# A change to a kernel

A Trainium2 kernel in raw Bass. Each change is traced through the code before it is run; then its result is given, and at the end why.

## The inputs

From the reference program:

~~~python
D_MODEL = 1024
BATCH = 1
SEQ = 512
DEPTH = 1
N_META = 16
BLOCK = 128
MLA_HEADS = 8
QK_NOPE = 64
QK_ROPE = 32
V_HEAD = 64
Q_LORA = 256
KV_LORA = 128
ROPE_THETA = 10000.0
MLA_WIDTH = MLA_HEADS * V_HEAD
CONV_CH = 512
CONV_K = 31
CONV_WIDTH = CONV_CH
MIX_WIDTH = MLA_WIDTH + CONV_WIDTH
IN_COLS = 2 * CONV_CH + Q_LORA + KV_LORA + QK_ROPE
N_KEYS = 128
N_EXPERTS = N_KEYS * N_KEYS
PEER_HEADS = 8
PEER_DK = 128
PEER_DK_HALF = PEER_DK // 2
PEER_TOPK = 16
PEER_CHUNK = 128
NORM_EPS = 1e-6
DEPTH_2 = 2
N_A_LAYERS = DEPTH_2 // 2
N_B_LAYERS = DEPTH_2 - N_A_LAYERS
CONV_WIDTH_2 = 3
FFN_HIDDEN = -(-8 * D_MODEL // (3 * 256)) * 256
N_HEADS = 16
N_KV_GROUPS = 4
HEADS_PER_GROUP = N_HEADS // N_KV_GROUPS
HEAD_DIM = 64
L_CMP = 32
D_CMP = 16
L_SLC = 64
N_SEL = 16
WINDOW = 512
CMP_HIDDEN = 256
Q_BLOCK = 64
N_KV_SETS = 6
RMS_EPS = 1e-5
NEG_INF = -1e30
FORCE_BONUS = 1e4
_drawn_inputs = setup_inputs
def setup_inputs(seed=0):
    out = dict(first_inputs(seed))
    for name, value in second_inputs(seed + 1).items():
        if name != "x":
            out[name + "_2"] = value
    return out
def setup_inputs(seed=0):
    import zlib
    import numpy as np
    out = dict(_drawn_inputs(seed))
    spreads = {}
    factors = {'g_q': 3.397,
     'b_conv_ln': 3.054,
     'g_out_attn': 3.25,
     'g_out_conv': 3.24,
     'g_ffn_norm': 7.147,
     'kv_norm_2': 8.0,
     'cmp_pe_k_2': 22.827,
     'cmp_pe_v_2': 60.604,
     'b_norm_2': 8.0,
     'f_norm_2': 3.506}
    for name, (base, spread) in spreads.items():
        noise = np.random.default_rng([zlib.crc32(name.encode()), seed]).standard_normal(out[name].shape)
        drawn = base * np.exp(spread * noise) if base else spread * noise
        out[name] = __import__('jax').numpy.asarray(drawn.astype(out[name].dtype))
    for name, factor in factors.items():
        out[name] = (out[name] * factor).astype(out[name].dtype)
    return out
~~~

## The kernel

This version passes the check below. Parts that the changes do not touch are left out, as marked.

~~~python
from contextlib import ExitStack
import numpy as np
import concourse.bass as bass
from concourse import mybir
F32 = mybir.dt.float32
F32R = mybir.dt.float32r
F16 = mybir.dt.float16
U32 = mybir.dt.uint32
ALU = mybir.AluOpType
ACT = mybir.ActivationFunctionType
AX = mybir.AxisListType.X
P = 128
D = 1024
DT = D // P
SEQ = 512
# ... lines 16 to 41 left out
HD = 64
# ... lines 43 to 71 left out
class Count:
# ... lines 73 to 77 left out
    def wait(self):
        self.eng.wait_ge(self.sem, self.n)
    def link(self, ins):
        self.step(ins)
        self.wait()
# ... lines 83 to 147 left out
class Feed:
    SLOTS = 3
    def __init__(self, nc, ctx, sb, parts):
        self.at = nc.sbuf_base
        self.buf = sb("w", [P, self.SLOTS, D])
        self.hi = sb("w_hi", [P, self.SLOTS, D], F32R)
        self.lo = sb("w_lo", [P, self.SLOTS, D], F32R)
# ... lines 155 to 212 left out
class SplitLinear:
    def __init__(self, st, slots, tiles, part, name="lin"):
        self.slots, self.tiles, self.ring = slots, tiles, part
        assert part.count >= len(tiles)
# ... lines 217 to 226 left out
    def run(self, pe, only=None):
        for n, x in enumerate(self.tiles):
# ... lines 229 to 249 left out
            for i, k in enumerate(x["ks"]):
# ... lines 251 to 253 left out
                for half, pair in enumerate(x["rhs"](k)):
                    mm = product(pe, self.slots[s][:, half, 0:pair[0].shape[-1]], (whi[:, c], wlo[:, c]), pair,
# ... lines 256 to 271 left out
class Split:
    def __init__(self, hi, lo):
        self.hi, self.lo = hi, lo
    def pair(self, *at):
        return self.hi[at], self.lo[at]
    def write_hi(self, dve, at, src):
        return dve.tensor_copy(self.hi[at], src)
    def write_lo(self, dve, at, src):
        return dve.tensor_tensor(self.lo[at], src, self.hi[at].bitcast(F32), ALU.subtract)
    def write_all(self, dve, own, src, n, there):
        for k in range(n + 1):
            if k:
                own.wait()
            if k < n:
                own.step(self.write_hi(dve, (slice(None), k), src[:, k, :]))
            if k:
                self.write_lo(dve, (slice(None), k - 1), src[:, k - 1, :]).then_inc(there, 1)
# ... lines 289 to 293 left out
class Norm:
# ... lines 295 to 350 left out
    def scale(self, dve, own, src, gain, split, out):
# ... lines 352 to 357 left out
        to, at = split
        for j in range(self.n + 2):
# ... lines 360 to 366 left out
            own.wait()
            if j >= 2:
                dve.nop().then_inc(out, 1)
# ... lines 370 to 407 left out
        self.after = like
# ... lines 409 to 457 left out
class Conv:
# ... lines 459 to 464 left out
    def run(self, dve, own, m, there=CT):
        for _ in range(m):
# ... lines 467 to 469 left out
            c = left[sum(self.taps) % len(left)]
# ... lines 471 to 488 left out
def front(kit, out):
    nc, t = kit.nc, kit.t
    with Stage(kit, "front") as st:
# ... lines 492 to 499 left out
        cqn = Split(st.sb("cq_hi", [P, 2, SEQ], F32R), st.sb("cq_lo", [P, 2, SEQ], F32R))
# ... lines 501 to 538 left out
        with nc.Block() as block:
# ... lines 540 to 555 left out
            def _(pe):
                def keys(c):
# ... lines 558 to 563 left out
                    for half in range(2):
                        mm = pe.matmul(ps[:, 6 + half, 0:HT], wkv[:, c * P:(c + 1) * P],
                                       ckv[:, half * HT:(half + 1) * HT], start=True, stop=True)
# ... lines 567 to 588 left out
            def _(act):
# ... lines 590 to 593 left out
                for key in order:
# ... lines 595 to 609 left out
                    elif kind == "q" and c < 2:
# ... lines 611 to 616 left out
                        act.nop().then_inc(free, 1)
# ... lines 618 to 622 left out
                    for what, c in beside.get(key, ()):
                        if what == "kv":
# ... lines 625 to 630 left out
                            act.nop().then_inc(kv_free, 1)
# ... lines 632 to 643 left out
            def _(dve):
                own = Count(dve, own_sem)
                dve.wait_ge(gains_in, 16)
                for j in range(DT + 1):
                    if j:
                        own.wait()
# ... lines 650 to 661 left out
                for key in order:
                    kind, c = key
                    if kind == "ckv":
# ... lines 665 to 667 left out
                        dve.nop().then_inc(free, 1)
                    elif kind == "cq":
# ... lines 670 to 672 left out
                        dve.nop().then_inc(free, 1)
# ... lines 674 to 677 left out
                    elif kind == "b":
# ... lines 679 to 685 left out
                        dve.nop().then_inc(free, 1)
                        if c == 0:
                            qn.variance(dve)
                    elif kind == "a":
# ... lines 690 to 693 left out
                        dve.nop().then_inc(free, 1)
# ... lines 695 to 701 left out
                    elif kind == "krope":
# ... lines 703 to 707 left out
                        own.wait()
                        dve.nop().then_inc(free, 1)
                        own.link(dve.tensor_tensor(rot[0:ROPE, 0, :], rot[0:ROPE, 0, :], rot[0:ROPE, 1, :], ALU.add))
                        dve.tensor_tensor(kr[:, :], rot[0:ROPE, 0, :], mix.rs[0:ROPE, :], ALU.mult).then_inc(kr_done, 1)
                    elif kind == "q" and c >= 2:
# ... lines 713 to 718 left out
                        own.wait()
                        dve.nop().then_inc(free, 1)
# ... lines 721 to 724 left out
                        own.wait()
                    if key in TAPS:
                        conv.run(dve, own, TAPS[key], there)
                own.wait()
class Attention:
    def __init__(self, st, items, s_slots, pt_slots, o_slots, pcols, flush, lag=2):
        self.items, self.st = items, st
# ... lines 732 to 737 left out
        n = len(items)
# ... lines 739 to 744 left out
        for i, it in enumerate(items):
            self.last[it["bank"]] = i
    def on_pe(self, pe, between=None):
        it, s, n_items = self.items, self.s, len(self.items)
# ... lines 749 to 782 left out
    def on_act(self, act, between=None):
        it, s, n_items = self.items, self.s, len(self.items)
        for n in range(n_items + self.lag + 1):
# ... lines 786 to 818 left out
            for b, i in self.last.items():
# ... lines 820 to 825 left out
    def on_dve(self, dve, between=None):
        it, s, n_items = self.items, self.s, len(self.items)
        own = Count(dve, s["steps"])
# ... lines 829 to 851 left out
def mla(kit, io):
    nc = kit.nc
    with Stage(kit, "mla") as st:
# ... lines 855 to 857 left out
        items = []
        off = 512 - NMETA
        for hp in range(HEADS // 2):
            for j in range(ST):
                for h in (2 * hp, 2 * hp + 1):
                    keys = (j + 1) * P
                    items.append(dict(
# ... lines 865 to 871 left out
        at = Attention(st, items, [flat[:, 0:1024], flat[:, 1024:2048]], [flat[:, 2048:2048 + 640]],
# ... lines 873 to 888 left out
        per_step = -(-(CK * CT - sum(conv.taps)) // conv_steps)
        first = conv_steps + 1
        with nc.Block() as block:
# ... lines 892 to 910 left out
                pool.tensor_tensor(io["attn_sum"][:, :], io["attn_sum"][:, :], squares[:, 2, :], ALU.add).then_inc(rows_added, 1)
                pool.wait_ge(rows_added, 2)
            @block.scalar
            def _(act):
                def square(row):
                    act.wait_ge(at.s["flushed"], row + 1)
                    act.activation(squares[:, row, :], attn[:, row, :], ACT.Square).then_inc(rows_squared, 1)
                def silu():
                    for c in range(CT):
                        act.wait_ge(ln.out, c + 1)
                        act.activation(acc[:, c, :], acc[:, c, :], ACT.Silu, bias=kit.gain("b_conv_ln", c),
                                       scale=kit.gain("g_conv_ln", c)).then_inc(silu_done, 1)
                    cn.squares(act)
                steps = {first + 2: lambda: ln.squares(act), first + 6: lambda: ln.take_root(act), first + 8: silu,
                         first + 12: lambda: cn.take_root(act)}
                for row in range(CT - 1):
                    steps[8 * row + 7 + at.lag + 3] = lambda row=row: square(row)
                at.on_act(act, lambda n: steps[n]() if n in steps else None)
            @block.vector
            def _(dve):
                own, taps = Count(dve, own_sem), Count(dve, conv_sem)
                conv.new_stage()
                def centre():
                    dve.wait_ge(ln_sum, 1)
                    own.link(dve.tensor_scalar(mu[:, :], ps[:, 6, :], 1.0 / CC, None, ALU.mult))
                    for c in range(CT):
                        dve.tensor_tensor(acc[:, c, :], acc[:, c, :], mu[:, :], ALU.subtract).then_inc(centred, 1)
                    dve.wait_ge(centred, CT)
                def factor():
                    dve.wait_ge(cn.root, 1)
                    own.link(dve.reciprocal(cn.rs, cn.rs))
                steps = {first + 1: centre, first + 3: lambda: ln.sum_on_dve(dve), first + 5: lambda: ln.variance(dve),
                         first + 7: lambda: ln.finish(dve, own), first + 9: lambda: cn.sum_on_dve(dve),
                         first + 11: lambda: cn.variance(dve), first + 13: factor,
                         first + 14: lambda: cn.scale(dve, own, cn.src, cn.gain, None, cn.out)}
                def between(n):
                    if n < conv_steps:
                        conv.run(dve, taps, per_step)
                    if n == conv_steps:
                        taps.wait()
                        for c in range(1, CT):
                            if c > 1:
                                dve.wait_ge(conv_done, c - 1)
                            dve.tensor_tensor(total[:, :], total[:, :] if c > 1 else acc[:, 0, :], acc[:, c, :], ALU.add)\
                               .then_inc(conv_done, 1)
                    if n in steps:
                        steps[n]()
                at.on_dve(dve, between)
HB = 8
# ... lines 960 to 972 stand in the diff
    U0, V0 = 2 * DT, 2 * DT + NK
    with Stage(kit, "peer") as st:
        ps = st.banks()
        xn, idx4, gate4 = io["xn"], io["idx"], io["gate"]
        base = nc.sbuf_base
        slab = st.sb("slab", [P, 54816 // 4])
        def at(name, off, shape, dt=F32):
            return nc.alloc_sbuf_tensor_at(f"peer_{name}", shape, dt, offset=base + off)
        keys = at("keys", 0, [P, PH, NK])
        qT = at("qT", 4096, [P, PH, SEQ])
        sc = at("scores", 20480, [P, NS, NK])
        rest = at("rest", 28672, [P, NS, NK])
        sv = at("sv", 36864, [P, PH, 2, TOPK])
        si = at("si", 37888, [P, NS, TOPK], U32)
        sif = at("sif", 38912, [P, 2, TOPK, PH], F16)
        cand = at("cand", 39424, [P, PH, NCAND])
        tops = at("tops", 43008, [P, PH, TOPK])
        sel = at("sel", 43520, [P, PH, TOPK], U32)
        ab = at("ab", 39424, [P, 4, PH * TOPK], U32)
        abf = at("abf", 46080, [P, 4, PH * TOPK])
        second = at("second", 48128, [P, PH * TOPK])
        ab16 = at("ab16", 48640, [P, 2, TOPK, PH], F16)
        three = at("three", 49152, [P, 3, PH * TOPK])
        tot = at("tot", 50688, [P, PH])
        places = at("places", 50720, [P, TOPK, TOPK * PH], F16)
        left = rest[:, :, :].rearrange("p (h a) n -> p h (a n)", a=2)[:, :, 0:NCAND]
# ... lines 999 to 1010 stand in the diff
                               mine=at(f"chosen_here{g}", small, [P, 2, n], U32),
                               fold=at(f"fold{g}", small + 8 * n, [P, n])))
# ... lines 1013 to 1019 stand in the diff
        mix = Split(nc.alloc_sbuf_tensor_at("peer_mix_hi", [P, 2 * CT, SEQ], F32R, offset=shared),
                    nc.alloc_sbuf_tensor_at("peer_mix_lo", [P, 2 * CT, SEQ], F32R, offset=shared + 2 * CT * SEQ * 4))
        G_at = shared + 2 * NK * QB * 4
        G = nc.alloc_sbuf_tensor_at("peer_gathered", [P, ROWS, D], F32, offset=G_at)
        rows = nc.alloc_sbuf_tensor_at("peer_token_rows", [P, D], F32, offset=G_at)
        chosen = nc.alloc_sbuf_tensor_at("peer_chosen", [P, 2, PH * TOPK], U32, offset=G_at + 4 * D)
        for g, x in enumerate(groups):
            x["acc"] = nc.alloc_sbuf_tensor_at(f"peer_gather_sum{g}", [P, D], F32, offset=shared + g * D * 4)
        an_bufs = (at("an_sq", 4096, [P, 2, SEQ]), at("an_rs", 8192, [P, SEQ]), io["attn_sum"])
        otmp = at("o_tmp", 12288, [P, 2, SEQ])
        Gs = nc.alloc_sbuf_tensor_at("peer_gates_out", [P, 2, NK, QB], F32, offset=shared)
        O2 = nc.alloc_sbuf_tensor_at("peer_second_hot", [P, 2, HB, NK], F16, offset=io["mixT_at"])
        O1 = nc.alloc_sbuf_tensor_at("peer_first_hot", [P, 2, 2, HB, NK], F16, offset=io["mixT_at"] + 2 * HB * NK * 2)
        iota = st.sb("iota", [P, NK], F16)
        Ao = st.sb("act_out", [P, AS, SEQ])
        groups[0]["row"] = nc.alloc_sbuf_tensor_at("peer_row_here0", [P, D], F32, offset=io["mixT_at"] + 12288)
        for g, x in enumerate(groups[1:]):
            x["row"] = st.sb(f"row_here{g + 1}", [P, D])
        total = nc.alloc_sbuf_tensor_at("peer_fn_total", [P, SEQ], F32, offset=io["mixT_at"] + 12288)
        ntmp = nc.alloc_sbuf_tensor_at("peer_fn_tmp", [P, 2, SEQ], F32, offset=io["mixT_at"])
        a_dram = nc.dram_tensor("peer_act", (NK * P, DTOK), F32, kind="Internal").ap()
        g_dram = nc.dram_tensor("peer_gate", (NK // QUAD * P, DTOK * QUAD), F32, kind="Internal").ap()
        mix_high, mix_split, o_free = st.sem("mix_high"), st.sem("mix_split"), st.sem("o_free")
        keys_in, places_in = st.sem("keys_loaded"), st.sem("places_loaded")
        normed = st.sem("rows_normed")
        hsum = st.sem("residual_added")
        q_copied = st.sem("q_copied")
        scored = st.sem("scored")
        s_copied = st.sem("s_copied")
        s_used = st.sem("s_used")
        shifted = st.sem("shifted")
        exped = st.sem("exped")
        ready = st.sem("gates_ready")
        turned = st.sem("turned")
        taken = st.sem("turned_copied")
        hot = st.sem("hot_made")
        gated = st.sem("gates_summed")
        gcopied = st.sem("gates_copied")
        g_stored = [st.sem(f"gates_stored{i}") for i in range(2)]
        g_in = [st.sem(f"gates_in{i}") for i in range(2)]
        gelued = st.sem("gelued")
        a_stored = [st.sem(f"act_stored{i}") for i in range(AS)]
        a_in = [st.sem(f"act_in{i}") for i in range(AS)]
        weighed = st.sem("weighed")
        w_hi, w_lo = st.sem("w_rounded"), st.sem("w_split")
        odone = st.sem("second_done")
        oadded = st.sem("second_added")
        own_sem = st.sem("vector_steps")
        experts_known = st.sem("experts_known")
        rows_turned = st.sem("rows_turned")
        rows_copied = st.sem("rows_copied")
        spread = st.sem("tokens_spread")
        fetched = [st.sem(f"expert_rows_in{i}") for i in range(ROWS)]
        row_used = st.sem("expert_rows_used")
        dotted = st.sem("dots_done")
        dots_gelued = st.sem("dots_gelued")
        summed = st.sem("gathered_sum_done")
        fn = Late(st, "fn", kit.real, DT, EPS1, lambda j: kit.gain("g_ffn_norm", j), ps[:, 4, :],
                  need=(hsum, lambda j: j + 1), bufs=(Ao[:, 0:2, :], Ao[:, 2, :], total))
        an = Late(st, "an", lambda j: io["mixT"][:, j, :], CT, EPS1, lambda j: kit.gain("g_out_attn", j), ps[:, 5, :],
                  bufs=an_bufs)
        ORDER = list(range(CT, 2 * CT)) + list(range(CT))
        PAIRS = (0, 2, 6)
        def output(n):
            def by(pe, whi, wlo):
                at = PAIRS[n % 3]
                if n >= 3:
                    pe.wait_ge(o_free, n - 2)
                for x, k in enumerate(ORDER):
                    pe.wait_ge(mix_split, x + 1)
                    c = slice(k * P, (k + 1) * P)
                    mm = product(pe, ps[:, at + x // CT, :], (whi[:, c], wlo[:, c]), mix.pair(slice(None), k),
                                 x % CT == 0, x % CT == CT - 1)
                return mm
            return by
        tiles = [tile(("o", n), by=output(n)) for n in range(DT)]
        tiles += [tile(("q", n), lambda k: [raw.pair(slice(None), k)], need=(fn.split, lambda k: k + 1))
                  for n in range(DT)]
        lin = SplitLinear(st, one_bank_slots(ps, 6, 2) + one_bank_slots(ps, 0, 2), tiles, kit.part("peer"))
        PER = HB // 4
        TURN = Q_WEIGHTS + 1
        blocks, START, of_route = [], [], []
        for r, j in enumerate(ROUTE):
            START.append(Q_WEIGHTS * r + len(blocks))
            mine = list(range(j * P, min((j + 1) * P, DTOK), HB))
            of_route.append(range(len(blocks), len(blocks) + len(mine)))
            blocks += mine
        n_blocks, per_slice = len(blocks), QB // HB
        n_slices = n_blocks // per_slice
        score_tile, turn_tile, block_tile = {}, {}, {}
        for r in range(ST):
            for half in range(2):
                score_tile[max(START[r] - 4, 0) + half] = (r, half)
# ... lines 1113 to 1118 stand in the diff
        SHARES = STEPS - EARLY + 3
        def second_step(n):
            return n - SHARES - 1 if 0 <= n - SHARES - 1 < STEPS else None
        with nc.Block() as block:
            @block.sync
            def _(sp):
                sp.dma_start(keys[:, :, :], t["peer_keys"].rearrange("p (h n) -> p h n", h=PH)).then_inc(keys_in, 16)
                sp.dma_start(iota[:, :], t["c_iota"]).then_inc(places_in, 16)
                lin.ring.load_to(sp, U0 + 3)
                sp.wait_ge(q_copied, DT)
                sp.dma_start(places[:, :, :], t["c_places"].rearrange("p (a n) -> p a n", a=TOPK)).then_inc(places_in, 16)
                lin.ring.load_to(sp, U0 + 5)
                stored = 0
                def load_gates(q):
                    if q >= 2:
                        sp.wait_ge(weighed, QUAD * (q - 1))
                    sp.dma_start(GQ[:, q % 2, :, :, :].rearrange("p j i t -> p (j i t)"),
                                 g_dram[q * P:(q + 1) * P, :]).then_inc(g_in[q % 2], 16)
                def load_act(n):
                    if n >= AS:
                        sp.wait_ge(weighed, n - AS + 1)
                    sp.dma_start(A[:, n % AS, 0:DTOK], a_dram[n * P:(n + 1) * P, :]).then_inc(a_in[n % AS], 16)
                for c in range(NK + 1):
                    lin.ring.load_to(sp, U0 + c + 6)
                    if c:
                        n = c - 1
                        sp.wait_ge(gelued, n + 1)
                        sp.dma_start(a_dram[n * P:(n + 1) * P, :], Ao[:, n % AS, 0:DTOK]).then_inc(a_stored[n % AS], 16)
                    if c == TURN + 3:
                        sp.wait_ge(experts_known, 2)
                        sp.wait_ge(rows_copied, 1)
                        for x in groups:
                            n, t0 = x["n"], x["first"] - (SEQ - P)
                            for e in range(x["rep"]):
                                sp.dma_start(x["mine"][e * n:(e + 1) * n, :, :],
                                             chosen[t0:t0 + n, :, e * n:(e + 1) * n]).then_inc(spread, 16)
                                sp.dma_start(x["row"][e * n:(e + 1) * n, :], rows[t0:t0 + n, :]).then_inc(spread, 16)
                    b = block_tile.get(c - 1)
                    if b is not None and (b + 1) % per_slice == 0:
                        s = b // per_slice
                        sp.wait_ge(gcopied, PER * (b + 1))
                        sp.dma_start(g_dram.rearrange("(q p) (j x) -> p q j x", p=P, j=DTOK // QB)[:, :, blocks[b] // QB, :],
                                     Gs[:, s % 2, :, :].rearrange("p (q i) t -> p q (i t)", i=QUAD))\
                            .then_inc(g_stored[s % 2], 16)
                    if c == NK - 6:
                        for i in range(2):
                            sp.wait_ge(g_stored[i], 16 * len(range(i, n_slices, 2)))
                        for q in range(2):
                            load_gates(q)
                        for n in range(AS):
                            sp.wait_ge(a_stored[n], 16)
                            load_act(n)
                for i in range(AS):
                    sp.wait_ge(a_stored[i], 16 * len(range(i, NK, AS)))
                for n in range(AS, NK):
                    load_act(n)
                    if n % QUAD == QUAD - 2 and 2 <= n // QUAD + 1 < NK // QUAD:
                        load_gates(n // QUAD + 1)
                    lin.ring.load_to(sp, V0 + n)
                lin.ring.load_to(sp, V0 + NK + 3)
            @block.gpsimd
            def _(pool):
                def fetch(s, table):
                    if s >= ROWS:
                        pool.wait_ge(row_used, s - ROWS + 1)
                    x = group_of[s % STEPS]
                    here, at0 = x["mine"], s % STEPS - x["s0"]
                    pool.indirect_dma_start(G[:, s % ROWS, :], None, table,
                                            bass.IndirectOffsetOnAxis(here[:, 0, at0:at0 + 1], 0))\
                        .then_inc(fetched[s % ROWS], 16)
                pool.wait_ge(an.squared, 1)
                pool.tensor_tensor(an.total[:, :], an.total[:, :], an.sq[:, 0, :], ALU.add).then_inc(an.added, CT)
                lin.ring.split_to(pool, 3)
                for n in range(DT):
                    lin.ring.split_to(pool, n + 4)
                    fn.on_pool(pool, n, n + 1)
                lin.ring.split_to(pool, U0 + 2)
                pool.wait_ge(spread, n_spread)
                for s in range(2 * STEPS):
                    fetch(s, t["peer_u"] if s < STEPS else t["peer_v"])
            @block.tensor
            def _(pe):
                lin.run(pe, lambda n: n < 1)
                an.on_pe(pe)
                lin.run(pe, lambda n: 1 <= n < DT)
                pe.wait_ge(o_free, DT - 2)
                lin.run(pe, lambda n: DT <= n < DT + 2)
                fn.on_pe(pe)
                pe.wait_ge(o_free, DT - 1)
                lin.run(pe, lambda n: n >= DT + 2)
                pe.wait_ge(keys_in, 16)
                pe.wait_ge(q_copied, DT)
# ... lines 1211 to 1217 stand in the diff
                        mm = pe.matmul(ps[:, 4 + h // 4, (h % 4) * NK:(h % 4 + 1) * NK],
                                       qT[lo:lo + P // 2, h, j * P:(j + 1) * P], keys[lo:lo + P // 2, h, :],
                                       start=True, stop=True)
                    mm.then_inc(scored, 1)
                def turn(j):
                    pe.wait_ge(ready, j + 1)
                    if j:
                        pe.wait_ge(taken, 4 * j)
                    for i in range(3):
                        mm = pe.transpose(ps[:, 6, i * P:(i + 1) * P], three[:, i, :], kit.ident[:, :])
# ... lines 1228 to 1234 stand in the diff
                        mm = pe.matmul(to, xn.lo[:, k, last].bitcast(F32), kit.ident[:, :], start=False, stop=True)
                    mm.then_inc(rows_turned, 1)
                def gate_block(b):
                    pe.wait_ge(hot, 3 * (b + 1))
                    for i in range(HB):
                        m = PER * b + i // 4
                        if i % 4 == 0 and m >= 2:
                            pe.wait_ge(gcopied, m - 1)
                        for piece in range(2):
                            mm = pe.matmul(ps[:, 2 + m % 2, (i % 4) * NK:(i % 4 + 1) * NK], O2[:, b % 2, i, :],
                                           O1[:, b % 2, piece, i, :], start=(piece == 0), stop=(piece == 1))
                        if i % 4 == 3:
                            mm.then_inc(gated, 1)
                for c in range(NK):
                    if c in score_tile:
                        score(*score_tile[c])
                    if c in turn_tile:
                        turn(turn_tile[c])
                        if turn_tile[c] == 0:
                            token_rows()
                    if c in block_tile:
                        gate_block(block_tile[c])
                    whi, wlo = lin.ring.take(pe, U0 + c)
                    if c == 0:
                        pe.wait_ge(normed, DT)
                    if c >= 2:
                        pe.wait_ge(gelued, c - 1)
                    for k in range(DT):
                        p = slice(k * P, (k + 1) * P)
                        mm = product(pe, ps[:, c % 2, 0:DTOK], (whi[:, p], wlo[:, p]),
                                     xn.pair(slice(None), k, slice(0, DTOK)), k == 0, k == DT - 1)
                    mm.then_inc(lin.done, 1)
                pe.wait_ge(gelued, NK)
                pe.wait_ge(gcopied, DTOK // 4)
                pe.wait_ge(rows_copied, 1)
                pe.wait_ge(taken, 4 * ST)
                for n in range(NK):
                    whi, wlo = lin.ring.take(pe, V0 + n)
                    pe.wait_ge(w_lo, n + 1)
                    if n == NK - 1:
                        pe.wait_ge(summed, 1)
                    for d in range(DT):
                        p = slice(d * P, (d + 1) * P)
                        mm = product(pe, ps[:, d, 0:DTOK], (whi[:, p], wlo[:, p]),
                                     Ws.pair(slice(None), n % WS, slice(0, DTOK)), n == 0, n == NK - 1)
                        if n == NK - 1:
                            if d == DT - 1:
                                mm.then_inc(lin.done, 1)
                            for x in groups:
# ... lines 1284 to 1289 left out
            def _(act):
# ... lines 1291 to 1304 left out
                def keep_scores(j, half):
                    act.wait_ge(scored, 2 * j + half + 1)
                    if j:
                        act.wait_ge(s_used, j)
                    for i in range(2):
                        act.activation(sc[:, :, :].rearrange("p (h a) n -> p h a n", a=2)[:, 4 * i:4 * i + 4, half, :],
                                       ps[:, 4 + i, :].rearrange("p (h n) -> p h n", h=4), ACT.Copy).then_inc(s_copied, 1)
# ... lines 1312 to 1320 left out
                for c in range(NK):
                    if c in score_tile:
                        keep_scores(*score_tile[c])
# ... lines 1324 to 1333 left out
                    if c >= AS:
                        act.wait_ge(a_stored[c % AS], 16 * (c // AS))
                    lin.ring.done_by(act, U0 + c + 1)
                    act.activation(Ao[:, c % AS, 0:DTOK], ps[:, c % 2, 0:DTOK], ACT.Gelu).then_inc(gelued, 1)
                lin.ring.round_to(act, V0 + SHARES)
                act.wait_ge(dotted, 1)
# ... lines 1340 to 1342 left out
            def _(dve):
# ... lines 1344 to 1369 left out
                for n in range(DT):
# ... lines 1371 to 1373 left out
                    dve.nop().then_inc(free, 1)
# ... lines 1375 to 1380 left out
                def hots(b):
# ... lines 1382 to 1393 left out
                    own.wait()
# ... lines 1395 to 1401 left out
                def first(s):
# ... lines 1403 to 1406 left out
                    own.wait()
                    dve.nop().then_inc(row_used, 1)
                dotted_to = [0]
                def early():
                    if dotted_to[0] == 0:
                        dve.wait_ge(spread, n_spread)
                    if dotted_to[0] < EARLY:
                        first(dotted_to[0])
                        dotted_to[0] += 1
                for r, j in enumerate(ROUTE):
                    dve.wait_ge(s_copied, 4 * (r + 1))
# ... lines 1418 to 1421 left out
                    own.wait()
# ... lines 1423 to 1428 left out
                    own.wait()
                    dve.nop().then_inc(s_used, 1)
# ... lines 1431 to 1434 left out
                    own.wait()
# ... lines 1436 to 1440 left out
                    own.wait()
# ... lines 1442 to 1449 left out
                    own.wait()
                    for h in range(PH):
                        own.step(dve.max(tops[:, h, 0:8], cand[:, h, :]))
                    own.wait()
# ... lines 1454 to 1457 left out
                    own.wait()
# ... lines 1459 to 1461 left out
                    own.wait()
# ... lines 1463 to 1466 left out
                    own.wait()
# ... lines 1468 to 1473 left out
                    own.wait()
# ... lines 1475 to 1478 left out
                    own.wait()
# ... lines 1480 to 1490 left out
                    own.wait()
# ... lines 1492 to 1496 left out
                    own.wait()
# ... lines 1498 to 1500 left out
                    weights()
                    dve.wait_ge(exped, r + 1)
                    own.link(dve.tensor_reduce(tot[:, :], tops[:, :, :], AX, ALU.add))
                    own.link(dve.reciprocal(tot[:, :], tot[:, :]))
                    dve.scalar_tensor_tensor(
                        out=three[:, 2, :].rearrange("p (k h) -> p h k", h=PH), in0=tops[:, :, :], scalar=GSCALE,
                        in1=tot[:, :].unsqueeze(2).to_broadcast([P, PH, TOPK]), op0=ALU.mult, op1=ALU.mult)\
                        .then_inc(ready, 1)
                    dve.wait_ge(ready, r + 1)
                    if r == 0:
                        dve.scalar_tensor_tensor(out=chosen[:, 0, :], in0=three[:, 0, :], scalar=float(NK), in1=three[:, 1, :],
                                                 op0=ALU.mult, op1=ALU.add).then_inc(experts_known, 1)
                        dve.tensor_copy(chosen[:, 1, :].bitcast(F32), three[:, 2, :]).then_inc(experts_known, 1)
                        dve.wait_ge(experts_known, 2)
                    dve.wait_ge(turned, r + 1)
                    def fourfold(i):
                        return ps[:, 6, i * P:(i + 1) * P].unsqueeze(2).to_broadcast([P, P, DUP])
                    for i in range(2):
                        dve.tensor_copy(idx4[:, i, :, :], fourfold(i)).then_inc(taken, 1)
                    dve.tensor_copy(gate4[:, 0, :, :], fourfold(2)).then_inc(taken, 1)
                    dve.wait_ge(taken, 4 * r + 3)
                    dve.tensor_tensor(gate4[:, 1, :, :], fourfold(2), gate4[:, 0, :, :], ALU.subtract).then_inc(taken, 1)
                    dve.wait_ge(taken, 4 * r + 4)
                    for b in of_route[r]:
                        weights()
                        hots(b)
                        if r:
                            early()
                dve.wait_ge(turned, ST)
                for x in groups:
                    n = x["n"]
                    own.link(dve.tensor_tensor(x["fold"][:, :], kit.ident[:, 0:n], kit.ident[:, n:2 * n], ALU.add))
                    for e in range(2, x["rep"]):
                        own.link(dve.tensor_tensor(x["fold"][:, :], x["fold"][:, :], kit.ident[:, e * n:(e + 1) * n], ALU.add))
                def second_of(s):
                    u = STEPS + s
                    x = group_of[s]
                    acc = x["acc"]
                    dve.wait_ge(fetched[u % ROWS], 16 * (u // ROWS + 1))
                    own.wait()
                    if s == x["s0"]:
                        ins = dve.tensor_scalar(acc[:, :], G[:, u % ROWS, :], share[:, s:s + 1], None, ALU.mult)
                    else:
                        ins = dve.scalar_tensor_tensor(out=acc[:, :], in0=G[:, u % ROWS, :], scalar=share[:, s:s + 1],
                                                       in1=acc[:, :], op0=ALU.mult, op1=ALU.add)
                    own.step(ins)
                    own.wait()
                    dve.nop().then_inc(row_used, 1)
                while ahead[0] < NK - 2:
                    weights()
                    for _ in range(2):
                        early()
                assert dotted_to[0] == EARLY
                for n in range(NK):
                    q, i = divmod(n, QUAD)
                    dve.wait_ge(a_in[n % AS], 16 * (n // AS + 1))
                    dve.wait_ge(g_in[q % 2], 16 * (q // 2 + 1))
                    x = Wf[:, n % 2, 0:DTOK]
                    if n >= 2:
                        dve.wait_ge(w_lo, n - 1)
                    dve.scalar_tensor_tensor(out=x.rearrange("p (j t) -> p j t", t=QB), in0=GQ[:, q % 2, :, i, :],
                                             scalar=1.0 / GSCALE, in1=A[:, n % AS, 0:DTOK].rearrange("p (j t) -> p j t", t=QB),
                                             op0=ALU.mult, op1=ALU.mult).then_inc(weighed, 1)
                    if first_step(n) is not None:
                        first(first_step(n))
                        if first_step(n) == STEPS - 1:
                            own.wait()
                            dve.nop().then_inc(dotted, 1)
                    if n == SHARES:
                        dve.wait_ge(dots_gelued, 1)
                        for group in groups:
                            at0 = slice(group["s0"], group["s0"] + group["n"])
                            own.step(dve.scalar_tensor_tensor(out=share[:, at0], in0=dots[:, at0], scalar=1.0 / GSCALE,
                                                              in1=group["mine"][:, 1, :].bitcast(F32), op0=ALU.mult, op1=ALU.mult))
                    if second_step(n) is not None:
                        second_of(second_step(n))
                        if second_step(n) == STEPS - 1:
                            dve.nop().then_inc(summed, 1)
                    if n >= WS:
                        lin.ring.done_by(dve, V0 + n - WS + 1)
                    lin.ring.split_to(dve, V0 + n + 1)
                    dve.wait_ge(weighed, n + 1)
                    Ws.write_hi(dve, (slice(None), n % WS, slice(0, DTOK)), x).then_inc(w_hi, 1)
                    dve.wait_ge(w_hi, n + 1)
                    Ws.write_lo(dve, (slice(None), n % WS, slice(0, DTOK)), x).then_inc(w_lo, 1)
                lin.ring.split_to(dve, V0 + NK + 2)
                for d in range(DT):
                    dve.wait_ge(odone, d + 1)
                    dve.tensor_tensor(kit.real(d), kit.real(d), ps[:, d, :], ALU.add).then_inc(oadded, 1)
                dve.wait_ge(oadded, DT)
def short(kit):
    nc, t = kit.nc, kit.t
    with Stage(kit, "short") as st:
        ps = st.banks()
        hn = Split(st.sb("hn_hi", [P, DT, SEQ], F32R), st.sb("hn_lo", [P, DT, SEQ], F32R))
        cbuf = st.sb("c", [P, 2, SEQ])
        cv = st.sb("cv", [P, 2, 2 + SEQ])
        u = Split(st.sb("u_hi", [P, DT, SEQ], F32R), st.sb("u_lo", [P, DT, SEQ], F32R))
        um = st.sb("u", [P, 2, SEQ])
        both = st.sb("gains", [P, DT])
        vc = st.sb("vc", [P, 2, SEQ])
        bu = st.sb("bu", [P, 2, SEQ])
        scale1, scale2 = st.sb("scale1", [P, SEQ]), st.sb("scale2", [P, SEQ])
        gf = Late(st, "gf", kit.real, DT, EPS1, lambda j: both[:, j:j + 1], ps[:, 7, :])
        an = Late(st, "an", kit.real, DT, EPS2, None, ps[:, 6, :], square_gain=lambda j: kit.gain("g_final", j), like=gf)
        normed = st.sem("normed")
# ... lines 1607 to 1616 left out
        with nc.Block() as block:
# ... lines 1618 to 1639 left out
            def _(act):
# ... lines 1641 to 1652 left out
                for i in range(DT):
# ... lines 1654 to 1658 left out
                    act.nop().then_inc(free, 1)
                lin.ring.round_to(act, len(tiles) + 2)
            @block.vector
            def _(dve):
# ... lines 1663 to 1679 left out
                for i in range(DT):
# ... lines 1681 to 1683 left out
                    dve.nop().then_inc(free, 1)
# ... lines 1685 to 1694 left out
                    dve.nop().then_inc(free, 1)
# ... lines 1696 to 1698 left out
                for n in range(DT):
# ... lines 1700 to 1704 left out
                    dve.nop().then_inc(free, 1)
def ffn(kit, layer, final=None):
    nc, t = kit.nc, kit.t
    with Stage(kit, f"ffn{layer}") as st:
        ps = st.banks()
        hn = Split(st.sb("hn_hi", [P, DT, SEQ], F32R), st.sb("hn_lo", [P, DT, SEQ], F32R))
# ... lines 1711 to 1714 left out
        mid = Split(st.sb("mid_hi", [P, FT, SEQ], F32R), st.sb("mid_lo", [P, FT, SEQ], F32R))
# ... lines 1716 to 1733 left out
        with nc.Block() as block:
# ... lines 1735 to 1774 left out
            def _(dve):
# ... lines 1776 to 1778 left out
                for i in range(FT):
# ... lines 1780 to 1784 left out
                    dve.nop().then_inc(free, 1)
# ... lines 1786 to 1790 left out
                    dve.nop().then_inc(free, 1)
# ... lines 1792 to 1799 left out
                for n in range(DT):
# ... lines 1801 to 1803 left out
                    dve.nop().then_inc(free, 1)
                if last is not None:
                    last.on_dve(dve, own)
def nsa_in(kit, io):
    nc, t = kit.nc, kit.t
    with Stage(kit, "nsain") as st:
        ps = st.banks()
        hn = Split(st.sb("hn_hi", [P, DT, SEQ], F32R), st.sb("hn_lo", [P, DT, SEQ], F32R))
# ... lines 1812 to 1828 left out
        def values(i):
            def by(pe, whi, wlo):
# ... lines 1831 to 1833 left out
                for half in range(2):
                    k, c = 2 * i + half, slice(half * SEQ, (half + 1) * SEQ)
# ... lines 1836 to 1863 left out
        with nc.Block() as block:
# ... lines 1865 to 1990 left out
            def _(dve):
# ... lines 1992 to 1999 left out
                for kind in range(2):
                    for n in range(2):
                        slot, free = lin.arrived(dve, ("k", 2 * kind + n))
                        for e in range(2):
                            g, half = 2 * n + e, slice(e * HD, (e + 1) * HD)
                            own.step(dve.tensor_tensor(raw[0:HD, g, :], slot[half, 0, :], rs[half, :], ALU.mult))
                            own.step(dve.tensor_tensor(raw[HD:P, g, 0:SEQ - 1], slot[half, 0, 1:SEQ], rs[half, 1:SEQ], ALU.mult))
                        own.wait()
                        dve.nop().then_inc(free, 1)
# ... lines 2009 to 2017 left out
                    own.wait()
                    dve.nop().then_inc(x_made, 1)
                for n in range(4, 8):
                    slot, free = lin.arrived(dve, ("k", n))
                    for e in range(2):
                        half = slice(e * HD, (e + 1) * HD)
                        dve.tensor_tensor(io["kT"][0:HD, (n - 4) // 2, 2 * (n % 2) + e, :], slot[half, 0, :], rs[half, :], ALU.mult)\
                           .then_inc(k_out, 1)
                    dve.wait_ge(k_out, 2 * (n - 3))
                    dve.nop().then_inc(free, 1)
# ... lines 2028 to 2031 left out
                for n in range(DT):
                    slot, free = lin.arrived(dve, ("q", n))
                    for e in range(2):
                        half = slice(e * HD, (e + 1) * HD)
                        dve.scalar_tensor_tensor(out=io["qT"][0:HD, 2 * n + e, :], in0=slot[half, 0, :], scalar=-HD ** -0.5,
                                                 in1=rs[half, :], op0=ALU.mult, op1=ALU.mult).then_inc(q_out, 1)
                    dve.wait_ge(q_out, 2 * (n + 1))
                    dve.nop().then_inc(free, 1)
# ... lines 2040 to 2056 left out
def nsa(kit, io):
    nc, t = kit.nc, kit.t
    with Stage(kit, "nsa") as st:
# ... lines 2060 to 2064 left out
        q2 = Split(HeadPairs([nc.alloc_sbuf_tensor_at(f"nsa_q_hi{i}", [R, 2, SEQ], F32R, offset=places[i])
# ... lines 2066 to 2068 left out
        kc2 = Split(st.sb("kc_hi", [R, NG, KC], F32R), st.sb("kc_lo", [R, NG, KC], F32R))
        vc2 = Split(nc.alloc_sbuf_tensor_at("nsa_vc_hi", [P, HPG, NG * HD], F32R, offset=places[NH // 2]),
# ... lines 2071 to 2078 left out
        pt = Split(st.sb("pt_hi", [P, XS, SEQ], F32R), st.sb("pt_lo", [P, XS, SEQ], F32R))
        ptc = Split(st.sb("ptc_hi", [P, SEQ], F32R), st.sb("ptc_lo", [P, SEQ], F32R))
# ... lines 2081 to 2098 left out
        segs_to = [sum(segs[:n + 1]) for n in range(n_units)]
        exps = [0 if h is None else len(SEGMENTS[i]) for g, h, i in units]
        exps_to = [sum(exps[:n + 1]) for n in range(n_units)]
        ones = [0 if h is None else 1 for g, h, i in units]
        plain_to = [sum(ones[:n + 1]) for n in range(n_units)]
        maxes = [0 if h is None else (1 if i == 2 else len(SEGMENTS[i])) for g, h, i in units]
        maxes_to = [sum(maxes[:n + 1]) for n in range(n_units)]
# ... lines 2106 to 2118 left out
        with nc.Block() as block:
# ... lines 2120 to 2281 left out
            def _(dve):
# ... lines 2283 to 2292 left out
                dve.nop().then_inc(lo_first, 2)
# ... lines 2294 to 2344 left out
                for s in range(n_units + TL_ + 2):
                    if s < n_units:
                        reduce(s)
                    if s == 1:
                        dve.wait_ge(mask_in, 16)
                        for a in range(HPG):
                            own.link(dve.tensor_scalar(vc2.hi[:, a, :], io["vc"][:, :], mask4[:, a:a + 1], None, ALU.mult))
                            dve.nop().then_inc(vc_made, 1)
# ... lines 2353 to 2359 left out
def nsa_out(kit, io):
    nc, t = kit.nc, kit.t
    with Stage(kit, "nsaout") as st:
        ps = st.banks()
        attn = Split(st.sb("attn_hi", [P, DT, SEQ], F32R), st.sb("attn_lo", [P, DT, SEQ], F32R))
# ... lines 2365 to 2369 left out
        with nc.Block() as block:
# ... lines 2371 to 2383 left out
            def _(dve):
                own = Count(dve, own_sem)
                attn.write_all(dve, own, io["attnT"], DT, split)
                for n in range(DT):
# ... lines 2388 to 2390 left out
                    dve.nop().then_inc(free, 1)
def build_program(nc, t, out, dump=None, upto=99):
    with ExitStack() as ctx:
# ... lines 2394 to 2399 left out
        with ExitStack() as late:
            sb = Lined(nc, late)
            xh, xl = sb("xn_hi", [P, DT, TL], F32R), sb("xn_lo", [P, DT, TL], F32R)
            io = {"hn": Split(xh[:, :, 0:T1], xl[:, :, 0:T1]),
                  "idx_at": nc.sbuf_base, "idx": sb("idx", [P, 2, P, DUP], F16), "gate": sb("gate", [P, 2, P, DUP], F16)}
            io["attn_sum"] = nc.alloc_sbuf_tensor_at("attn_sum", [P, SEQ], F32, offset=io["idx_at"])
            io["xn"] = Split(io["hn"].hi[:, :, 0:SEQ], io["hn"].lo[:, :, 0:SEQ])
# ... lines 2407 to 2431 left out
        with ExitStack() as qkv:
# ... lines 2433 to 2438 left out
            io["k2"] = Split(sb("k_hi", [HD + 2, 2, NG, SEQ], F32R),
                             nc.alloc_sbuf_tensor_at("nsa_k_lo", [HD + 2, 2, NG, SEQ], F32R, offset=io["kT_at"]))
            io["v2"] = Split(sb("v_hi", [P, ST, 2 * NG * HD], F32R),
# ... lines 2442 to 2538 left out
def kernel(**inputs):
# ... lines 2540 to 2542 left out
    laid = lay_out({k: np.asarray(v) for k, v in inputs.items()})
    laid.update(constants())
    arrays, aps = {}, {}
    for name, a in laid.items():
# ... lines 2547 to 2553 left out
~~~

## The check

Each version is built for the chip and then run in the instruction-level simulator with its race detector on. The run must end, and the outputs must be finite and agree with the reference within bounds. A version can fail by a data race, a semaphore race, a deadlock, NaN or inf, wrong values, a read of memory that it has not written, or a refusal by the build. The simulator fills memory that was never written with NaN and refuses most reads of bytes that still belong to an earlier tile.

## Change 1, to the kernel above

~~~diff
--- before.py
+++ after.py
@@ -960,13 +960,13 @@
 QB = 16
 QUAD = 8
 DUP = 4
-GROUPS = ((64, 448), (32, 416))
+GROUPS = ((64, 448),)
 STEPS = sum(n for n, first in GROUPS)
 DTOK = SEQ - STEPS
 ROWS = 4
 ROUTE = (3, 0, 1, 2)
 Q_WEIGHTS = 15
-EARLY = 76
+EARLY = 64
 def peer(kit, io):
     nc, t = kit.nc, kit.t
     NS = 2 * PH
@@ -999,12 +999,12 @@
         eq = at("eq", 28672, [P, 2, TOPK, TOPK * PH], F16)
         raw = Split(at("raw_hi", 20480, [P, DT, SEQ], F32R), at("raw_lo", 36864, [P, DT, SEQ], F32R))
         GQ = at("gates", 0, [P, 2, DTOK // QB, QUAD, QB])
-        Wf = at("w", 26624, [P, 2, SEQ])
+        Wf = at("w", 28672, [P, 2, SEQ])
         WS = 3
-        Ws = Split(at("w_hi", 30720, [P, WS, SEQ], F32R), at("w_lo", 36864, [P, WS, SEQ], F32R))
+        Ws = Split(at("w_hi", 32768, [P, WS, SEQ], F32R), at("w_lo", 38912, [P, WS, SEQ], F32R))
         AS = 3
-        A = at("act_in", 46080, [P, AS, SEQ])
-        groups, small = [], 44032
+        A = at("act_in", 47104, [P, AS, SEQ])
+        groups, small = [], 45056
         for g, (n, first) in enumerate(GROUPS):
             s0 = sum(m for m, _ in GROUPS[:g])
             groups.append(dict(n=n, first=first, s0=s0, rep=P // n,
@@ -1013,7 +1013,7 @@
             small += 12 * n
         dots = at("dots", small, [P, STEPS])
         share = at("shares", small + 4 * STEPS, [P, STEPS])
-        assert small + 8 * STEPS <= 46080 and 2 * DTOK * QUAD * 4 <= 26624
+        assert small + 8 * STEPS <= 47104 and 2 * DTOK * QUAD * 4 <= 28672
         group_of = [g for g in groups for _ in range(g["n"])]
         shared = nc.sbuf_base
         room = st.sb("room", [P, 2 * CT * SEQ * 2])
@@ -1113,6 +1113,7 @@
             turn_tile[START[r] + TURN] = r
             for i, b in enumerate(of_route[r]):
                 block_tile[START[r] + TURN + 1 + i] = b
+        scored_first = sum(c <= TURN and half == 0 for c, (r, half) in score_tile.items())
         n_spread = 32 * sum(x["rep"] for x in groups)
         def first_step(n):
             return EARLY + n if EARLY + n < STEPS else None
@@ -1211,7 +1212,7 @@
                 def score(r, half):
                     j = ROUTE[r]
                     pe.wait_ge(s_copied, 4 * r + 2 * half)
-                    if r == 2:
+                    if r == scored_first:
                         pe.wait_ge(rows_copied, 1)
                     for h in range(PH):
                         lo = half * (P // 2)
@@ -1228,7 +1229,7 @@
                     mm.then_inc(turned, 1)
                 def token_rows():
                     last = slice(SEQ - P, SEQ)
-                    pe.wait_ge(s_copied, 8)
+                    pe.wait_ge(s_copied, 4 * scored_first)
                     for k in range(DT):
                         to = ps[:, 4 + k // 4, (k % 4) * P:(k % 4 + 1) * P]
                         pe.matmul(to, xn.hi[:, k, last].bitcast(F32), kit.ident[:, :], start=True, stop=False)
~~~

### Trace

1. Hunks in order.
- Constants: `GROUPS` drops `(32, 416)`, so STEPS goes from 96 to 64 and DTOK from 416 to 448. EARLY goes from 76 to 64.
- Slab offsets: Wf moves to 28672, w_hi to 32768, w_lo to 38912, A to 47104, and `small` starts at 45056.
- The assert takes the new limits 47104 and 28672.
- `scored_first` is new, counted from `score_tile`.
- `score`: the `rows_copied` wait moves from `r == 2` to `r == scored_first`.
- `token_rows`: the wait `s_copied` 8 becomes `4 * scored_first`.

2. Slab bytes.
- GQ is 2·28·8·16·4 = 28672, so it spans 0 to 28672.
- Wf is 4096, ending at 32768. w_hi is 6144, ending at 38912. w_lo is 6144, ending at 45056.
- `mine` is 45056 to 45568 and `fold` is 45568 to 45824. After that `small` is 45824.
- `dots` runs to 46080 and `share` to 46336. A is 47104 to 53248, inside the slab's 54816.
- The assert evaluates 46336 <= 47104 and 28672 <= 28672. Both hold, so the build gets past this line.

3. Do the small tiles hit routing buffers that are still alive? `mine` is filled by DMA at c == 19 and `dots` is written by early steps, both while routes run. `sel` ends at 44032 and `abf` starts at 46080. `mine` and `dots` lie between those two. `share` does overlap `abf` (46080 to 46336), but it is written only at n == SHARES in the second loop. On the in-order Vector queue that follows every route, and the last route's `wait_ge(ready, r + 1)` and `wait_ge(turned, ST)` stand before it. No clash shows.

4. Schedule of blocks.
- Route 0 is j = 3: range(384, 448, 8) gives 8 blocks (4 before). The other routes give 16 each, so n_blocks = 56 and n_slices = 28.
- START[0] = 0, START[1] = 15 + 8 = 23, START[2] = 30 + 24 = 54, START[3] = 45 + 40 = 85.
- Turn tiles are 16, 39, 70 and 101. The last block tile is 85 + 17 + 15 = 117, before the sync queue's gate waits at c == 122.
- `g_stored[i]` is awaited at 16·14 each, and 28 slices alternate over two semaphores, 14 each. Those counts meet.

5. `scored_first`. Score tiles are 0, 1 for route 0 and 19, 20 for route 1. Only c = 0 with half 0 is <= 16, so `scored_first` = 1. Under the old constants START[1] was 19, route 1 stood at 15 and 16, and the count was 2, matching the old literals. `token_rows` at c = 16 now waits `s_copied` >= 4, which route 0's two halves give at two increments each. The old value 8 would have asked for copies of scores issued only at c = 19 and 20. Route 1 then waits for `rows_copied` before overwriting banks 4 and 5. The lines that increment `rows_copied` are left out, but the order in the tensor queue is consistent.

6. Spreading tokens: rep = 128 // 64 = 2 and t0 = 448 - 384 = 64. The source partitions are 64 to 128, with columns e·64 to e·64 + 64. n_spread = 64, and two trips of two DMAs of 16 each give 64. That wait is met.

7. Early steps: does `assert dotted_to[0] == EARLY` hold? Blocks of routes 1 to 3 call `early()` 48 times. The remaining 16 need 8 trips of the final while loop. The old version needed 28 more, hence at least 14 trips. Four more blocks now call `weights()`, whose body is left out. If each such call stands in for one trip, at least 10 remain. The assert looks safe.

8. The second loop on the Vector engine, with EARLY equal to STEPS. `return EARLY + n if EARLY + n < STEPS else None`: at n = 0, 64 + 0 < 64 is false, so None. At n = 1, 65 < 64 is false, and so on to n = 127. In the old version n = 0 to 19 gave 76 to 95, and n = 19 met `first_step(n) == STEPS - 1`.

9. What hangs on that branch? It holds `own.wait()` and `dve.nop().then_inc(dotted, 1)`, nested in `if first_step(n) is not None:`. Now it is never emitted. Could `early()` supply the increment when it performs step 63? `early()` calls `first(dotted_to[0])`, whose printed tail increments `row_used` only. Four lines of `first` are left out. The old code reached step 95 through the printed branch, which carries its own increment, so nothing printed suggests a second source for `dotted`.

10. Who waits? The scalar queue, after its first loop, has `act.wait_ge(dotted, 1)`. The semaphore stays at 0 there, so the activation feeding `dots_gelued` does not run. SHARES = 64 - 64 + 3 = 3, so at n = 3 the Vector queue issues `dve.wait_ge(dots_gelued, 1)` and stops. `weighed` stays at 4.

11. Spread of the stall: the tensor queue waits `w_lo` for n = 3, value 4, with only three tiles split before the stop (the `weighed` increment at n = 3 precedes the wait; the split follows it). The sync queue waits on `weighed` for further loads. gpsimd fetches second-pass rows 64 to 67 into the four slots and then waits `row_used` 65, which only `second_of(0)` at n = 4 raises. Nothing outside this set can release it.

12. Remaining place: `second_step` would run n = 4 to 67 and raise `summed` at 67, a correct count but unreachable. The list `groups[1:]` is empty, so there are no extra row buffers.

13. Weighing: layout, asserts, score order and spread counts all hold on the printed lines. The missing `dotted` increment is certain on every schedule and no race is seen before it. The forecast is a hang: Scalar waits on `dotted`, Vector on `dots_gelued`, and the rest behind them. The small residual is that a left-out line might raise `dotted`.

Verdict before the run: it deadlocks (chance of passing: 4 in 100).

### Result

The version deadlocked.

~~~text
DeadlockException: Deadlock detected!
simulate(): machine quiescent with 7 timeline(s) still parked — deadlock:
  Core 0: ACT is stuck at I-13941 (Activation, kernel.py:1341): peer_dots_done (Sem157) is 0 and must be >= 1. Nothing found on this core adds to it.
  Core 0: PL is stuck at I-4130 (RegisterMove, just before kernel.py:1187): peer_expert_rows_used (Sem156) is 64 and must be >= 65. DVE I-16116 (EventSemaphore, just before kernel.py:187) would add 1, but comes 9 instructions after I-16100, where DVE is stuck; 63 more instructions would add to it.
  Core 0: SP is stuck at I-3283 (DMACopy, kernel.py:1141): peer_weighed (Sem142) is 4 and must be >= 5. DVE I-16111 (TensorScalarPtr, kernel.py:1562) would add 1, but comes 6 instructions after I-16100, where DVE is stuck; 123 more instructions would add to it.
  Core 0: DVE is stuck at I-16100 (TensorScalarPtr, kernel.py:1574): peer_dots_gelued (Sem158) is 0 and must be >= 1. ACT I-13941 (Activation, kernel.py:1341) would add 1, but ACT is stuck at it.
  Core 0: PE is stuck at I-9497 (EventSemaphore, just before kernel.py:207): w_split (Sem110) is 163 and must be >= 164. PL I-17918 (TensorTensor, kernel.py:187) would add 1, but comes 134 instructions after I-4130, where PL is stuck; 321 more instructions would add to it.
~~~

## Trying a fix

Steps 8 to 10 already found this: ACT at line 1341 sees `peer_dots_done` at 0 against 1, and DVE at line 1574 waits for `peer_dots_gelued`. With EARLY and STEPS both 64 the nested increment is never emitted; the repair takes it out of the step branch.

~~~diff
--- before.py
+++ after.py
@@ -1565,7 +1565,7 @@
                     if first_step(n) is not None:
                         first(first_step(n))
-                        if first_step(n) == STEPS - 1:
-                            own.wait()
-                            dve.nop().then_inc(dotted, 1)
+                    if n == max(STEPS - EARLY, 1) - 1:
+                        own.wait()
+                        dve.nop().then_inc(dotted, 1)
                     if n == SHARES:
                         dve.wait_ge(dots_gelued, 1)
~~~

Now n = 0 raises `dotted` once, after `own.wait()` has covered all 64 early dots, so Scalar can supply `dots_gelued` before Vector asks at n = 3. With 76 and 96 the condition still picks n = 19. Second steps run at n = 4 to 67 and raise `summed`. The accumulator shares bytes with `Gs`, but `g_in` orders it after the stores. The left-out fold lines remain the main risk. Chance of passing: 90 in 100.

The patched version passed the check.

The pass, which was not on a chip, confirms that emitting the increment at n = 0 completes the run and that the check found no second fault behind it. The patch cures the fault and gives up no part of the change. It adds no needless order, since the dots were already due before the increment. By the printed lines, raising it inside the `if n == SHARES:` block, after an `own.wait()` and ahead of `dve.wait_ge(dots_gelued, 1)`, would also serve; no run tested it.

## Why change 1 failed

A wait needs an increment that is actually emitted, whatever the constants. That rule comes from the code and the message. In the starting kernel EARLY 76 was below STEPS 96, so n = 19 emitted it. A chip would hang too (not run); the Trainium skill's page on debugging hangs lists unsatisfiable semaphore waits as a cause.

The trace in hindsight. The forecast was right, by the real cause. Steps 8 to 10 decided it.

Step 11 is false in "the tensor queue waits `w_lo` for n = 3, value 4": `lin.ring.take(pe, V0 + n)` comes before that wait, and the message has PE at `w_split`, 163 of 164, likely the weight ring's semaphore inside that take. `w_lo` is also created as `st.sem("w_split")`, but it rises once per tile and stands at 3 here, and the message prints this stage's semaphores with the prefix `peer_`, so 163 is not its count.

Step 9 rested on four left-out lines of `first`, and step 10 on unseen ACT lines; the message settles both. Steps 5 and 7 left the `rows_copied` increments and the trips of `weights()` open; the run got past them, and the patched version passes with both unchanged.

To carry over. When a constant change moves all steps of a split loop into its early part, check that any completion increment nested in the later part's last trip is still emitted, and who waits for it.
